# A change to a kernel

A Trainium2 kernel in Tile. Each change is traced through the code before it is run; then its result is given, and at the end why.

## The inputs

From the reference program:

~~~python
D_MODEL = 1024
BATCH = 1
SEQ = 512
DEPTH = 2
WIDTH_A = D_MODEL // 2
HEAD_DIM_A = 64
N_HEADS_A = WIDTH_A // HEAD_DIM_A
DILATED_BRANCHES = ((128, 1), (512, 4), (2048, 16))
ROPE_THETA = 10000.0
WIDTH_R = D_MODEL // 4
N_HEADS_R = 4
V_DIM_R = WIDTH_R // N_HEADS_R
QK_DIM_R = V_DIM_R // 2
RET_CHUNK = 128
WIDTH_G = D_MODEL // 4
N_HEADS_G = 4
V_DIM_G = WIDTH_G // N_HEADS_G
QK_DIM_G = V_DIM_G // 2
GLA_LOW_RANK = 16
GLA_TAU = 16.0
GLA_CHUNK = 64
MIX_WIDTH = WIDTH_A + WIDTH_R + WIDTH_G
PROJ_SIZES = (WIDTH_A, WIDTH_A, WIDTH_A,
              N_HEADS_R * QK_DIM_R, N_HEADS_R * QK_DIM_R, WIDTH_R, WIDTH_R,
              N_HEADS_G * QK_DIM_G, N_HEADS_G * QK_DIM_G, WIDTH_G, WIDTH_G, GLA_LOW_RANK)
PROJ_WIDTH = sum(PROJ_SIZES)
D_FF = 128 * ((8 * D_MODEL // 3 + 127) // 128)
CONV_WIDTH = 3
DEEPNORM_ALPHA = (2 * DEPTH) ** 0.25
DEEPNORM_BETA = (8 * DEPTH) ** -0.25
LN_EPS = 1e-5
HEAD_NORM_EPS = 1e-6
A_WIDTH = 512
A_CONV = 3
B_WIDTH = 512
def setup_inputs(seed=0):
    out = dict(first_inputs(seed))
    for name, value in second_inputs(seed + 1).items():
        if name != "x":
            out[name + "_2"] = value
    return out
def setup_inputs(seed=0):
    import zlib
    import numpy as np
    out = dict(_drawn_inputs(seed))
    spreads = {}
    factors = {'b_alpha': 5.006,
     'mix_scale': 3.635,
     'conv_b': 4.278,
     'ab_conv_b_bias_2': 5.798,
     'ab_ln_g_2': 2.968,
     'ab_ln_b_2': 7.905,
     'diff_lam_2': 2.88,
     'diff_norm_g_2': 3.28,
     'moe_br_g_2': 37.185,
     'moe_br_e_2': 21.751}
    for name, (base, spread) in spreads.items():
        noise = np.random.default_rng([zlib.crc32(name.encode()), seed]).standard_normal(out[name].shape)
        drawn = base * np.exp(spread * noise) if base else spread * noise
        out[name] = jnp.asarray(drawn.astype(out[name].dtype))
    for name, factor in factors.items():
        out[name] = (out[name] * factor).astype(out[name].dtype)
    return out
~~~

## The kernel

This version passes the check below. Parts that the changes do not touch are left out, as marked.

~~~python
import math
from contextlib import ExitStack, nullcontext
from itertools import chain
import numpy as np
import concourse.bacc as _bacc
import concourse.bass as bass
import concourse.tile as tile
from concourse import mybir
from concourse.bass_utils import run_bass_kernel_spmd
F32 = mybir.dt.float32
F32R = mybir.dt.float32r
I32 = mybir.dt.int32
# ... lines 13 to 17 left out
OP = mybir.AluOpType
AX = mybir.AxisListType
PSUM = bass.MemoryType.PSUM
DRAM = bass.MemoryType.DRAM
T = 512
D = 1024
NT = 4
KD = 8
DFF = 2816
NFF = 22
ALPHA = 4.0 ** 0.25
NEG = -1.0e30
NSLOT = 39
NRING = 10
SURE = 28
PRE = 3
OOB = 2048
RND = 12582912.0
NPT = 24
NPP = 3
NP0 = 20
NPD = 5
NPB = 2
def constants():
# ... lines 42 to 64 left out
    c["c_tri"] = np.stack([(a < b), np.ones_like(a < b)], 1).astype(f)
    c["c_iota"] = np.tile(np.arange(128, dtype=f)[None], (128, 1))
    nv = 32 + PRE
    col = np.zeros((128, 24), f)
    col[:nv, 0] = np.where(p[:nv] < PRE, 1.0, 4.0)
    col[:nv, 1] = np.where(p[:nv] < PRE, 1.0, np.where(p[:nv] < 32, 0.0, 1.0))
    col[:nv, 2] = p[:nv] >= 32
# ... lines 72 to 78 stand in the diff
    q = np.arange(nv)[:, None]
    c["c_ord"] = np.concatenate([np.tile(128.0 * (q < np.arange(32)), (1, NT)), 128.0 * (q < 32 + np.arange(PRE)),
                                 q <= np.arange(nv)], 1).astype(f)
    c["c_isscale"] = ((np.arange(48) // 8) % 3 == 1).astype(f).reshape(48, 1)
    c["c_desc"] = np.tile(np.concatenate([4.0 - np.arange(4), 32.0 - np.arange(32)]).astype(f)[None], (128, 1))
    n = np.arange(0, 2048)
    lr = np.log(np.maximum(n, 1).astype(f) / f(16)) / f(math.log(8.0))
# ... lines 86 to 93 left out
    c["c_step"] = np.arange(T, dtype=f)[None]
    c["c_eq4"] = ((p[:, None] // 32) == np.arange(4)[None, :]).astype(f)
    inv = (1.0 / (f(10000.0) ** (np.arange(0, 64, 2, dtype=f) / f(64)))).astype(f)
    ang = (np.arange(T, dtype=f)[:, None] * inv[None, :]).astype(f)
    cr, sr = np.cos(ang).T, np.sin(ang).T
    c["c_ropea"] = np.stack([np.tile(cr, (4, 1)), np.tile(np.concatenate([-sr, sr]), (2, 1))], 1).astype(f)
    inv = (1.0 / (f(10000.0) ** (np.arange(0, 32, 2, dtype=f) / f(32)))).astype(f)
    ang = (np.arange(T, dtype=f)[:, None] * inv[None, :]).astype(f)
    cr = np.concatenate([np.cos(ang).T, np.cos(ang).T])
    sr = np.concatenate([-np.sin(ang).T, np.sin(ang).T])
    c["c_roper"] = np.stack([np.tile(cr, (4, 1)), np.tile(sr, (4, 1))], 1).astype(f)
    return c
def run(gen):
    for _ in gen:
        pass
# ... lines 109 to 116 left out
def zip_run(main, bg, per, drain=True):
# ... lines 118 to 128 left out
    return bass.AP(tensor=ap_row.tensor, offset=ap_row.offset, ap=[[0, 128], [1, n]])
class Carve:
    def __init__(self, *aps):
        self.aps = [[ap, 0] for ap in aps]
    def __call__(self, shape, dt=F32):
# ... lines 134 to 137 left out
        for a in self.aps:
            if a[1] + words <= a[0].shape[1]:
                break
        v = a[0][:shape[0], a[1]:a[1] + words]
# ... lines 142 to 144 left out
        names = "abc"[:len(shape) - 1]
        if len(names) > 1:
            v = v.rearrange("p (%s) -> p %s" % (" ".join(names), " ".join(names)), **{m: d for m, d in zip(names, shape[1:])})
        return v
class Halves:
    def __init__(self, K, cols):
        self.K, self.cols = K, cols
    def load(self):
        self.w = []
        for ap in self.cols:
            raw = self.K.load(ap, [8, 256])
            self.w += [self.K.split(raw[:, :, s * 128:s * 128 + 128], [8, 128]) for s in range(2)]
    def first(self):
        K = self.K
        K.need(1)
        self.ps = []
        for i, w in enumerate(self.w):
            ps = K.mm("acc")
            K.fm_half(ps, w, 0)
            self.ps.append(ps)
            if i == 1:
                K.need(2)
        K.need(3)
    def second(self, i):
        self.K.fm_half(self.ps[i], self.w[i], 1)
        return self.ps[i]
class HybridStart:
    def __init__(self, K, l):
# ... lines 173 to 190 stand in the diff
        K.need(t)
        ts = slice(t * 128, (t + 1) * 128)
        acc = K.mm("acc")
        for k in range(KD):
            h, lo = self.w[k // 2]
            K.mm3(acc[:, :400], K.xh[:, k, ts], K.xl[:, k, ts], h[:, k % 2], lo[:, k % 2], k == 0, k == KD - 1)
        return acc
    def after(self, t):
        self.K.pend[t] = lambda: self.K.make_xT(t)
    def first(self):
        self.acc = [self.tile(t) for t in range(NT)]
class ModStart:
    def __init__(self, K, l, hv):
        self.K, self.l, self.hv = K, l, hv
        self.load, self.first = hv.load, hv.first
    def begin(self, ab, eng=None):
        self.ab = ab
        for i, p in enumerate((1, 0)):
            (eng or self.K.nc.gpsimd).dma_start(ab[:, i], bcast(self.K.mod[self.l][p], D))
    def after(self, t):
        h = self.K.modulated(t, self.ab)
        self.K.pend[t] = lambda: self.K.make_xT(t, h)
class OutProj:
    def __init__(self, K, w, order, scale=None, after=None):
        self.K, self.order, self.scale, self.after = K, order, scale, after
        self.wo = w.rearrange("(k p) n -> p k n", p=128)
        self.ws, self.acc = {}, {}
    def weights(self, i):
        K = self.K
        raw = K.load(self.wo[:, self.order[i]:self.order[i] + 2], [2, D])
        for s in range(2):
            if self.scale is not None:
                with K.tc.issue_after(self.after) if self.after else nullcontext():
                    K.nc.gpsimd.tensor_tensor(raw[:, s], raw[:, s], self.scale, op=OP.mult)
            self.ws[self.order[i] + s] = K.split(raw[:, s], [D])
    def products(self, t, ks, hfs, start, stop):
        K = self.K
        ts = slice(t * 128, (t + 1) * 128)
        for hf in hfs:
            if (t, hf) not in self.acc:
                self.acc[t, hf] = K.mm("acc" if hf else "mm")
        for k in ks:
            h, lo = self.ws[k]
# ... lines 234 to 242 left out
    def second(self, done, mid=None):
# ... lines 244 to 247 left out
        for t in range(NT):
            self.products(t, self.order[4:], (0, 1), False, True)
            done(t, [self.acc[t, hf] for hf in range(2)])
            if t > 1:
                self.K.need(t - 2)
class Final:
    def __init__(self, K):
        self.K = K
    def begin(self, ab, eng=None):
        self.g = ab[:, 0:1]
        (eng or self.K.nc.gpsimd).dma_start(self.g[:, 0], bcast(self.K.I["final_norm_g_2"], D))
        self.o = self.K.O["out"].rearrange("o (t p) d -> p (o t) d", p=128)
    def load(self):
        pass
    def after(self, t):
        self.K.nc.sync.dma_start(self.o[:, t], self.K.modulated(t, self.g))
    def first(self):
        pass
class Kern:
    def __init__(self, ctx, tc, ins, outs, upto=None):
        self.ctx, self.tc, self.nc = ctx, tc, tc.nc
        self.I, self.O, self.upto = ins, outs, upto
# ... lines 270 to 272 left out
        self.small = ctx.enter_context(tc.tile_pool(name="small", bufs=4))
        b = self.base
        self.ringt = b.tile([128, 3, 2048], F32, name="ringt")
        self.bufs = [self.ringt[:, i] for i in range(3)]
        self.rn = 0
        spt = b.tile([128, 4, 2, 1024], F32R, name="spt")
        self.sps = self.sps0 = [(spt[:, i, 0], spt[:, i, 1]) for i in range(4)]
        self.sn = self.hn = 0
        self.pend = {}
        self.x = b.tile([128, NT, D], F32, name="x")
        self.xh = b.tile([128, KD, T], F32R, name="xh")
        self.xl = b.tile([128, KD, T], F32R, name="xl")
# ... lines 285 to 291 stand in the diff
        self.stopped = False
        self.dram = ctx.enter_context(tc.tile_pool(name="dram", bufs=1, space=DRAM))
        self.mod = [self.dram.tile([6, D], F32, name="mod%d" % i) for i in range(2)]
    def const(self, name, shape, dt=F32, pool=None):
        t = (pool or self.base).tile(shape, dt, name=name)
        self.nc.scalar.dma_start(t, self.I[name])
        return t
    def act_tables(self, index):
        i = mybir.InstLoadActFuncSet(name=self.nc.get_next_instruction_name(), act_func_set_id=index, ins=[], outs=[],
                                     engine=mybir.EngineType.Activation)
        self.tc.keep_in_program_order(self.nc.scalar.add_instruction(i))
# ... lines 303 to 305 left out
    def load(self, ap, shape):
        t = self.bufs[self.rn % len(self.bufs)]
        self.rn += 1
        n = 1
        for s in shape:
            n *= s
        v = t[:, :n]
        if len(shape) == 2:
            v = v.rearrange("p (a b) -> p a b", b=shape[1])
        self.nc.sync.dma_start(v, ap)
        return v
    def split_buf(self, shape):
        n = 1
        for d in shape:
            n *= d
        self.sn += 1
        def view(t):
            v = t[:, :n]
            if len(shape) == 2:
                v = v.rearrange("p (a b) -> p a b", b=shape[1])
            elif len(shape) == 3:
# ... lines 327 to 343 stand in the diff
        m(out, lh, rl, start=False, stop=False, **kw)
        m(out, ll, rh, start=False, stop=stop, **kw)
    def fm(self, w, tag="mm"):
        ps = self.mm(tag)
        for k in range(KD):
            self.mm3(ps, w[0][:, k], w[1][:, k], self.xh[:, k], self.xl[:, k], k == 0, k == KD - 1)
        return ps
    def fm_half(self, ps, w, hf):
        ts = slice(hf * 256, hf * 256 + 256)
        for k in range(KD):
            self.mm3(ps[:, ts], w[0][:, k], w[1][:, k], self.xh[:, k, ts], self.xl[:, k, ts], k == 0, k == KD - 1, skip_group_check=True)
    def make_xT(self, t, src=None):
        nc = self.nc
        src = self.x[:, t] if src is None else src
        for hf in range(2):
            ps = self.mm("mm")
            for k in range(4):
                nc.tensor.transpose(ps[:, k * 128:(k + 1) * 128], src[:, (hf * 4 + k) * 128:(hf * 4 + k + 1) * 128], self.ident)
            v = ps.rearrange("p (k n) -> p k n", n=128)
            ks = slice(hf * 4, hf * 4 + 4)
            self.hilo(self.xh[:, ks, t * 128:(t + 1) * 128], self.xl[:, ks, t * 128:(t + 1) * 128], v)
    def layer_norm(self, t, gb, eps):
        nc = self.nc
        x = self.x[:, t]
        st = self.small.tile([128, 2, 6], F32, name="st", tag="st")
        for h in range(2):
            nc.vector.bn_stats(st[:, h], x[:, h * 512:(h + 1) * 512])
        mv = self.small.tile([128, 4], F32, name="mv", tag="mv")
# ... lines 372 to 375 left out
        nc.vector.scalar_tensor_tensor(x, x, mv[:, 0:1], gb[:, 0], op0=OP.subtract, op1=OP.mult)
# ... lines 377 to 384 left out
    def hybrid(self, l, start):
# ... lines 386 to 393 left out
        with ExitStack() as es:
            pa = es.enter_context(tc.tile_pool(name="attn", bufs=1, reuse_waits="tile"))
            wk = es.enter_context(tc.tile_pool(name="awork", bufs=2, reuse_waits="tile"))
            w_in = I["w_in"][l].rearrange("(k p) n -> p k n", p=128)
# ... lines 398 to 415 left out
            def tm_proj(c0, n, dst):
                kper = 2048 // n
                acc = [self.mm("acc") for _ in range(NT)]
                for k0 in range(0, KD, kper):
                    raw = self.load(w_in[:, k0:k0 + kper, c0:c0 + n], [kper, n])
                    for s in range(2):
                        kh = kper // 2
                        h, lo = self.split(raw[:, s * kh:(s + 1) * kh], [kh, n])
                        for t in range(NT):
                            ts = slice(t * 128, (t + 1) * 128)
                            for k in range(kh):
                                kk = k0 + s * kh + k
# ... lines 428 to 469 left out
            def blocks(c0, n, emit):
                late = None
                for cc in range(0, n, 256):
                    raw = self.load(w_in[:, :, c0 + cc:c0 + cc + 256], [8, 256])
# ... lines 474 to 487 left out
            def rope(dst, ps, which, tab):
# ... lines 489 to 491 left out
                def late():
                    p2 = self.mm()
# ... lines 494 to 560 left out
            def r_steps():
                acc = [self.mm("acc") for _ in range(2)]
                for k in range(NT):
                    n = 512 - 128 * k
                    sb = [self.mm() for _ in range(4)]
                    for h in range(4):
                        hs = slice(32 * h, 32 * h + 32)
# ... lines 568 to 570 left out
                    for h in range(4):
                        p = wk.tile([128, 512], F32, name="pp", tag="pp", bufs=4)
                        v.tensor_tensor(p[:, :n], sb[h][:, :n], c["c_decay"][:, h, :n], op=OP.mult)
                        ps.append(p)
                    yield
                    for h in range(4):
                        hh = h % 2
                        nc.tensor.matmul(acc[h // 2][64 * hh:64 * hh + 64, k * 128:], vr[:, k, 64 * h:64 * h + 64], ps[h][:, :n],
                                         start=(k == 0), stop=(k == NT - 1), skip_group_check=True)
# ... lines 580 to 586 left out
            def pair_qk(j, i):
                n = 128 * (i + 1)
                qs = slice(i * 128, i * 128 + 128)
                sb = [self.mm() for _ in range(2)]
                for a in range(2):
                    r = slice(64 * a, 64 * a + 64)
                    nc.tensor.matmul(sb[a][:, :n], qa[j][r, qs], ka[j][r, :n], start=True, stop=True, tile_position=(64 * a, 0))
                ps = []
                for a in range(2):
                    p = wk.tile([128, 512], F32, name="pp", tag="pp", bufs=4)
                    sm = self.small.tile([128, 4], F32, name="sm", tag="sm", bufs=8)
                    v.tensor_tensor_reduce(p[:, :n], sb[a][:, :n], c["c_lnc"][:, 512 - n:], 1.0, -3.0e38,
                                           op0=OP.add, op1=OP.max, accum_out=sm[:, 0:1])
                    v.tensor_scalar(sm[:, 1:2], sm[:, 0:1], -0.125, None, op0=OP.mult)
                    sc.activation(p[:, :n], p[:, :n], AF.Exp, bias=sm[:, 1:2], scale=0.125, accum_out=sm[:, 2:3])
                    v.reciprocal(sm[:, 3:4], sm[:, 2:3])
                    v.tensor_scalar(p[:, :n], p[:, :n], sm[:, 3:4], None, op0=OP.mult)
                    ps.append(p)
                return ps
            def pair_pv(j, i, ps, po):
                n = 128 * (i + 1)
                qs = slice(i * 128, i * 128 + 128)
                for a in range(2):
                    pt = self.mm("acc")
                    for k in range(i + 1):
                        nc.tensor.transpose(pt[:, k * 128:k * 128 + 128], ps[a][:, k * 128:k * 128 + 128], self.ident)
                    ptb = wk.tile([128, 512], F32, name="pt", tag="pt", bufs=2)
                    sc.activation(ptb[:, :n], pt[:, :n], AF.Copy)
                    ps[a] = ptb
                for k in range(i + 1):
                    for a in range(2):
                        h = 2 * j + a
                        nc.tensor.matmul(po[64 * a:64 * a + 64, qs], va[:, k, 64 * h:64 * h + 64], ps[a][:, k * 128:k * 128 + 128],
                                         start=(i == 0 and k == 0), stop=(i == NT - 1 and k == i), skip_group_check=True)
                if i == NT - 1:
                    sc.activation(yr[:, j], po, AF.Copy)
            def a_steps():
                prev, po = None, None
                pend = []
                for j in range(4):
                    for i in range(NT):
# ... lines 628 to 633 left out
                        if j and i == 0:
                            pend.append(head_norm(j - 1))
# ... lines 636 to 651 left out
                def f(i, ps):
                    z = att[:, base - 4 + i]
                    sc.activation(z, ps, AF.Silu)
                    v.tensor_tensor(yr[:, base + i], yr[:, base + i], z, op=OP.mult)
# ... lines 656 to 666 left out
    def ffn(self, l, nxt):
        nc, tc, I = self.nc, self.tc, self.I
        v, sc, gp = nc.vector, nc.scalar, nc.gpsimd
        with ExitStack() as es:
            pf = es.enter_context(tc.tile_pool(name="ffn", bufs=1, reuse_waits="tile"))
            wk = es.enter_context(tc.tile_pool(name="fwork", bufs=2, reuse_waits="tile"))
            ext = pf.tile([128, 4, 2, 1024], F32R, name="fsplit")
            ext = [(ext[:, i, 0], ext[:, i, 1]) for i in range(4)]
# ... lines 675 to 727 left out
            def ada(cb):
                acc = wk.tile([128, 512], F32, name="ada", tag="ada", bufs=2)
                for k0 in (0, 4):
                    raw = wk.tile([128, 4, 512], F32, name="adaw", tag="adaw", bufs=2)
# ... lines 732 to 760 left out
            def down_weights(grp):
                ws, nk = [], len(grp)
                for hf in range(2):
                    raw = self.load(wd[:, grp[0]:grp[0] + nk, hf * 512:hf * 512 + 512], [nk, 512])
# ... lines 765 to 788 left out
            for gi, grp in enumerate(groups):
                last = gi == len(groups) - 1
# ... lines 791 to 829 left out
    def modulated(self, t, ab):
# ... lines 831 to 833 left out
        junk = self.junk[self.hn % len(self.junk)] if early else h
# ... lines 835 to 849 left out
    def transposed_rows(self, pool, aps, n, name):
        nc = self.nc
        res = []
        for i, ap in enumerate(aps):
            r, w = ap.shape
            raw = pool.tile([r, w], F32, name="%sr%d" % (name, i))
# ... lines 856 to 866 left out
    def conv_mixers(self, start):
        nc, tc, I = self.nc, self.tc, self.I
        v, sc, gp = nc.vector, nc.scalar, nc.gpsimd
        gp.dma_start(self.g, bcast(self.mod[0][2], D))
        with ExitStack() as es:
            pa = es.enter_context(tc.tile_pool(name="cm", bufs=1, reuse_waits="tile"))
            wk = es.enter_context(tc.tile_pool(name="cwork", bufs=2, reuse_waits="tile"))
# ... lines 874 to 887 left out
            w_in = I["ab_w_in_2"][0].rearrange("(k p) n -> p k n", p=128)
# ... lines 889 to 924 left out
            def ahead():
                n = len(ws)
                if n % 2 == 0 and len(raws) < len(chunks):
                    c0 = chunks[len(raws)][0]
# ... lines 929 to 931 left out
            with tc.manual_schedule(engines={getattr(mybir.EngineType, n) for n in ("PE", "DVE", "Activation", "Pool")}):
                c0 = chunks[0][0]
# ... lines 934 to 960 left out
                for j in range(4):
                    self.hilo(self.xh[:, j], self.xl[:, j], ya[:, j])
# ... lines 963 to 973 left out
            for j in range(4):
                v.tensor_tensor(u[:, j], u[:, j], ps, op=OP.subtract)
# ... lines 976 to 980 left out
            r = wk.tile([128, 512], F32, name="v", tag="v", bufs=1)
# ... lines 982 to 984 left out
            for j in range(4):
                v.tensor_tensor(u[:, j], u[:, j], r, op=OP.mult)
                sc.activation(u[:, j], u[:, j], AF.Silu, scale=vt[:, 4 + j:5 + j], bias=vt[:, 8 + j:9 + j])
                self.hilo(self.xh[:, 4 + j], self.xl[:, 4 + j], u[:, j])
        return op
    def moe(self, l, op, nxt):
        nc, tc, I = self.nc, self.tc, self.I
# ... lines 992 to 1003 stand in the diff
            ext = [pa.tile([128, 2048], F32, name="mring%d" % i) for i in range(NRING)]
# ... lines 1005 to 1011 stand in the diff
            W = {}
            regs = {}
            srcs = ((I["moe_w_gate_2"], 4, 512), (I["moe_w_up_2"], 4, 512), (I["moe_w_down_2"], 2, 1024))
            seq = [(0, 0, ch) for ch in range(2)]
            for s in range(NSLOT):
                near = ((0, 1), (1, 0), (0, 2)) if s + 1 < SURE else ((0, 1), (0, 2), (1, 0))
                seq += [(s + d, w, ch) for d, w in near if s + d < NSLOT for ch in range(2)]
            place = {c: n for n, c in enumerate(seq)}
            def load_chunk(n):
                if n >= len(seq):
                    return
                s, w, ch = seq[n]
                if s < PRE:
                    e, kw = slice(s, s + 1), {}
                else:
                    if (s, blk[0]) not in regs:
                        regs[s, blk[0]] = nc.sync.value_load(ei[0:1, s:s + 1], min_val=0, max_val=31)
                    e, kw = ds(regs[s, blk[0]], 1), {"cond": nb[0] > s}
                w, kk, m = srcs[w]
                src = w[l:l + 1, e].rearrange("o e (k p) n -> p (o e k) n", p=128)
                dst = bufs[n % RD].rearrange("p (a b) -> p a b", b=m)
                nc.sync.dma_start(dst, src[:, ch * kk:ch * kk + kk], **kw)
                W[n] = dst
            nb, blk = [None], [0]
            c = {}
            for n, sh in (("c_tri", [128, 2, 128]), ("c_iota", [128, 128]), ("c_col", [128, 24]), ("c_desc", [128, 36]), ("c_ord", [32 + PRE, 160 + 2 * PRE])):
                c[n] = new(sh)
                gp.dma_start(c[n], I[n])
            wr = new([128, KD, 36])
            gp.dma_start(wr[:, :, :4], I["moe_wr_g_2"][l].rearrange("(k p) n -> p k n", p=128))
            gp.dma_start(wr[:, :, 4:], I["moe_wr_e_2"][l].rearrange("(k p) n -> p k n", p=128))
            br = new([128, 36])
            gp.dma_start(br[:, :4], bcast(I["moe_br_g_2"][l], 4))
            gp.dma_start(br[:, 4:], bcast(I["moe_br_e_2"][l], 32))
            wrs = aT.rearrange("p a b c -> p (a b c)")[:, :KD * 72].rearrange("p (k n) -> p k n", n=72)
            self.hilo(wrs[:, :, :36], wrs[:, :, 36:], wr)
# ... lines 1048 to 1128 left out
            nc.tensor.matmul(p4, trib[:, 0], m34[:, :, :32], start=True, stop=False, skip_group_check=True)
            for u in range(1, NT):
                nc.tensor.matmul(p4[:, u:], trib[:, 1], m34[:, :NT - u, :32], start=False, stop=False, skip_group_check=True)
# ... lines 1132 to 1134 left out
            cc = new([128, 2])
            v.tensor_scalar(cc[:nv, 0:1], pc[:nv, 0:1], 63.5, 1.0 / 128, op0=OP.add, op1=OP.mult)
            v.tensor_scalar(cc[:nv, 0:1], cc[:nv, 0:1], RND, RND, op0=OP.add, op1=OP.subtract)
            v.tensor_scalar(cc[:nv, 0:1], cc[:nv, 0:1], c["c_col"][:nv, 0:1], c["c_col"][:nv, 1:2], op0=OP.min, op1=OP.max)
            nbk = new([nv, 128], BF16)
            v.tensor_scalar(nbk, c["c_tri"][:nv, 1], cc[:nv, 0:1], c["c_col"][:nv, 2:3], op0=OP.mult, op1=OP.subtract)
            nc.tensor.matmul(pr[:, :128], nbk, ordb[:, :128], start=False, stop=True, skip_group_check=True)
            ps = self.mm()
            nc.tensor.matmul(ps[:, :PRE], nbk, ordb[:, 128:128 + PRE], start=True, stop=True, skip_group_check=True)
            nc.tensor.matmul(ps[:nv, 4:5], ordb[:, 128 + PRE:], nbk[:, 0:1], start=False, stop=True, skip_group_check=True)
            thr = c["c_col"][:, 20:20 + PRE]
            ex = new([128, PRE])
            mk = new([128, NT, PRE])
            full = [128, NT, PRE]
            v.tensor_tensor(mk, p4[:, :, :PRE], thr[:, None, :].to_broadcast(full), op=OP.is_ge)
            v.tensor_tensor(ex, ps[:, :PRE], thr, op=OP.subtract)
            v.tensor_tensor(mk, mk, ex[:, None, :].to_broadcast(full), op=OP.mult)
            v.tensor_tensor(p4[:, :, :PRE], p4[:, :, :PRE], mk, op=OP.add)
            ge = new([nv, 40], BF16)
            v.tensor_scalar(ge, c["c_iota"][:nv, :40], ps[:nv, 4:5], None, op0=OP.is_ge)
            pi = self.mm()
            nc.tensor.matmul(pi[0:1, :40], dlb, ge, start=True, stop=True, skip_group_check=True)
            nc.tensor.matmul(pi[0:1, 40:41], nbk[:, 0:1], trib[:nv, 1, 0:1], start=False, stop=True, skip_group_check=True)
            od = new([128, 2, NT, 32])
            v.tensor_tensor(od, oh, p4[:, None].to_broadcast([128, 2, NT, 32]), op=OP.mult)
            d8 = new([128, 3, 8])
            v.tensor_reduce(d8[:, 0].rearrange("p (j t) -> p j t", t=NT), od, axis=AX.X, op=OP.add)
            v.tensor_scalar(d8[:, 1], d8[:, 0], -63.5, 1.0 / 128, op0=OP.add, op1=OP.mult)
            v.tensor_scalar(d8[:, 1], d8[:, 1], RND, RND, op0=OP.add, op1=OP.subtract)
            v.scalar_tensor_tensor(d8[:, 2], d8[:, 1], -128.0, d8[:, 0], op0=OP.mult, op1=OP.add)
            ei = pa.tile([1, 41], I32, name="ei")
# ... lines 1166 to 1187 stand in the diff
                g8 = gt.rearrange("p j t o -> p (j t) o")
                gp3 = new([128, 3, 8, 1], BF16)
                for a in range(3):
                    v.tensor_copy(gp3[:, a], g8)
                    if a < 2:
                        v.tensor_tensor(g8, g8, gp3[:, a], op=OP.subtract)
                    v.tensor_tensor(B[:, :, 2 + a], eq, gp3[:, a].to_broadcast(b40), op=OP.mult)
                ps = self.mm()
                for i in range(8):
                    for a in range(3):
                        nc.tensor.matmul(ps[:, :40], A[:, i], B[:, i, 2 + a], start=(i + a == 0), stop=(i == 7 and a == 2))
# ... lines 1199 to 1209 stand in the diff
            def turn(s):
                xgh, xgl = rows(s)
# ... lines 1212 to 1218 stand in the diff
            accs = [self.mm("acc") for _ in range(4)]
            used = [0]
            def bank():
                used[0] += 1
                return accs[used[0] % 4]
            def product(ps, s, w, ch):
# ... lines 1225 to 1231 stand in the diff
                load_chunk(n + RD)
            def gate(s, ch):
                if ch == 0:
                    G[s] = bank()
                product(G[s], s, 0, ch)
            def compute(s):
                if s >= SURE:
                    turn(s)
                    if s + 1 < NSLOT:
                        gather(s + 1)
                    for ch in range(2):
                        gate(s, ch)
                up = bank()
                for ch in range(2):
                    product(up, s, 1, ch)
                sc.activation(sg, G[s], AF.Silu)
                v.tensor_tensor(sg, sg, up, op=OP.mult)
                more = s + 1 < SURE
                if more:
                    turn(s + 1)
                    gather(s + 2)
                    gate(s + 1, 0)
                ps = self.mm("mm")
                for k in range(4):
                    nc.tensor.transpose(ps[:, k * 128:k * 128 + 128], sg[:, k * 128:k * 128 + 128], self.ident)
                self.hilo(ah, al, ps.rearrange("p (k n) -> p k n", n=128))
                if more:
                    gate(s + 1, 1)
                py = [bank() for _ in range(2)]
                for k in range(4):
                    n = place[s, 2, k // 2]
                    h, lo = self.split(W[n][:, k % 2], [D])
                    if k % 2:
                        load_chunk(n + RD)
                    for hf in range(2):
                        cs = slice(hf * 512, hf * 512 + 512)
                        self.mm3(py[hf], ah[:, k], al[:, k], h[:, cs], lo[:, cs], k == 0, k == 3)
# ... lines 1269 to 1289 stand in the diff
                blk[0] = s + 1
                with tc.If(nb[0] > s):
                    compute(s)
                    if s + 1 < NSLOT:
# ... lines 1294 to 1308 stand in the diff
            for t in range(NT):
                for j in range(2):
                    eng = v if j or not t else gp
                    eng.tensor_tensor(self.x[:, t], self.x[:, t], idle[t][:, j * D:j * D + D], op=OP.add)
                nxt.after(t)
                if t > 1:
# ... lines 1315 to 1317 left out
    def debug_begin(self, s):
        with self.tc.tile_pool(name="dbg", bufs=1) as pool:
            t = pool.tile([128, 3, D], F32, name="dbgt")
            self.hbufs, self.junk = [t[:, 2]], None
            s.begin(t[:, :2])
            s.load()
# ... lines 1324 to 1330 left out
    def bias_tables(self, posk):
        nc, tc, I = self.nc, self.tc, self.I
        v = nc.vector
        out = self.dram.tile([12, T, T], F32, name="bias")
        with ExitStack() as es:
            pa = es.enter_context(tc.tile_pool(name="bt", bufs=1))
            wk = es.enter_context(tc.tile_pool(name="btw", bufs=2))
            rb = pa.tile([128, 2, 12], F32, name="rb")
            src = I["rel_bias_2"]
            v.memset(rb, 0.0)
            for a in range(4):
                nc.scalar.dma_start(rb[32 * a:32 * a + 32, 0], src)
                nc.scalar.dma_start(rb[32 * a + 1:32 * a + 32, 1], src[:31])
            v.tensor_tensor(rb[:, 0], rb[:, 0], rb[:, 1], op=OP.subtract)
# ... lines 1345 to 1376 left out
    def near_tables(self):
        nc = self.nc
        out = self.dram.tile([12, 128, 640], F32, name="wtab")
        with self.tc.tile_pool(name="nt", bufs=1) as pa:
# ... lines 1381 to 1412 left out
    def attn_mixers(self, start):
        nc, tc, I = self.nc, self.tc, self.I
        v, sc, gp = nc.vector, nc.scalar, nc.gpsimd
        li = 0.8 - 0.6 * math.exp(-0.3)
        with ExitStack() as es:
# ... lines 1418 to 1428 left out
            w_in = I["cd_w_in_2"][0].rearrange("(k p) n -> p k n", p=128)
# ... lines 1430 to 1443 left out
            raw = self.load(w_in[:, :, 1792:1832], [8, 40])
            h, lo = self.split_buf([8, 128])
# ... lines 1446 to 1470 left out
    def attn_core(self, general, w_in, qi, ki, wi, identb, la, dg, on):
        nc, tc, I = self.nc, self.tc, self.I
        v, sc, gp = nc.vector, nc.scalar, nc.gpsimd
        nm = "amg" if general else "amf"
        with ExitStack() as es:
# ... lines 1476 to 1491 left out
            pa = es.enter_context(tc.tile_pool(name=nm, bufs=1))
            wk = es.enter_context(tc.tile_pool(name=nm + "w", bufs=2))
# ... lines 1494 to 1496 left out
            def blocks(c0, n, dst):
                for i in range(0, n, 2):
                    raw = self.load(w_in[:, :, c0 + i * 128:c0 + i * 128 + 256], [8, 256])
# ... lines 1500 to 1503 left out
            def tokens(c0, dst):
                acc = [self.mm("acc") for _ in range(NT)]
                for k0 in (0, 4):
                    raw = self.load(w_in[:, k0:k0 + 4, c0:c0 + 512], [4, 512])
                    for s in range(2):
                        h, lo = self.split(raw[:, 2 * s:2 * s + 2], [2, 512])
                        for t in range(NT):
                            ts = slice(t * 128, t * 128 + 128)
                            for k in range(2):
                                kk = k0 + 2 * s + k
# ... lines 1514 to 1556 left out
            def selection():
# ... lines 1558 to 1561 left out
                else:
                    tops = []
                    for t in range(1, NT):
                        tops.append((yield from indexer(t)))
# ... lines 1566 to 1571 left out
            def table(m):
                if not general and m < len(turn):
                    b = wk.tile([128, 512], F32, name="bt", tag="bt", bufs=2 if general else 4)
                    w = wtab[turn[m]]
                    gp.dma_start(b, bass.AP(tensor=w.tensor, offset=w.offset + 127, ap=[[639, 128], [1, 512]]))
                    tab[turn[m]] = b
            def bias_rows(h, t):
                if not general:
                    return tab[h][:, 512 - extent(t):]
                b = wk.tile([128, 512], F32, name="bt", tag="bt", bufs=2 if general else 4)
                gp.dma_start(b, bias[h, t * 128:t * 128 + 128])
                return b
            def scores(j, t):
                n = extent(t)
                isC, jj = j > 3, j % 4
                ts = slice(t * 128, t * 128 + 128)
# ... lines 1588 to 1590 left out
                for a in range(2):
                    r = slice(64 * a, 64 * a + 64)
                    nc.tensor.matmul(sb[a][:, :n], q_[r, jj, ts], k_[r, jj, :n], start=True, stop=mask is None, tile_position=(64 * a, 0))
                if mask is not None:
                    for a in range(2):
                        nc.tensor.matmul(sb[a][:, :n], identb, mask[:, t, :n], start=False, stop=True)
                ps = []
                bt = [bias_rows(h, t) for h in heads[j]]
                for a in range(2):
                    p = wk.tile([128, 512], F32, name="pp", tag="pp", bufs=4)
                    sm = self.small.tile([128, 4], F32, name="sm", tag="sm", bufs=8)
                    v.tensor_tensor_reduce(p[:, :n], sb[a][:, :n], bt[a if isC else 0], -0.125, 3.0e38, op0=OP.add, op1=OP.min,
                                           accum_out=sm[:, 0:1])
                    sc.activation(p[:, :n], p[:, :n], AF.Exp, bias=sm[:, 0:1], scale=-1.0, accum_out=sm[:, 1:2])
                    v.reciprocal(sm[:, 2:3], sm[:, 1:2])
                    ps.append((p, sm))
                if isC:
                    res = []
                    for p, sm in ps:
                        dgn = wk.tile([128, 128], F32, name="dgn", tag="dgn", bufs=4)
                        v.tensor_scalar(dgn, self.ident, sm[:, 2:3], None, op0=OP.mult)
                        res.append((p, dgn))
                    return res
                (p1, s1), (p2, s2) = ps
                v.tensor_scalar(s2[:, 3:4], s2[:, 2:3], la[:, 3:4], None, op0=OP.mult)
                v.tensor_scalar(p1[:, :n], p1[:, :n], s1[:, 2:3], None, op0=OP.mult)
                v.scalar_tensor_tensor(p1[:, :n], p2[:, :n], s2[:, 3:4], p1[:, :n], op0=OP.mult, op1=OP.add)
                return [(p1, None)]
            def values(j, t, ps, po):
                n = extent(t)
                isC, jj = j > 3, j % 4
                ts = slice(t * 128, t * 128 + 128)
                pts = []
                for p, dgn in ps:
                    pt = self.mm("acc")
                    for k in range(n // 128):
                        ks = slice(k * 128, k * 128 + 128)
                        if dgn is None:
                            nc.tensor.transpose(pt[:, ks], p[:, ks], self.ident)
                        else:
                            nc.tensor.matmul(pt[:, ks], p[:, ks], dgn, start=(k == 0), stop=True, skip_group_check=True)
                    ptb = wk.tile([128, 512], F32, name="pt", tag="pt")
                    sc.activation(ptb[:, :n], pt[:, :n], AF.Copy)
                    pts.append(ptb)
                for k in range(n // 128):
                    kw = dict(start=(t == 0 and k == 0), stop=(t == NT - 1 and k == n // 128 - 1), skip_group_check=True)
                    for a, ptb in enumerate(pts):
# ... lines 1638 to 1707 left out
def emit(ctx, tc, ins, outs, upto=None, start=None):
    K = Kern(ctx, tc, ins, outs, upto)
# ... lines 1710 to 1743 left out
def kernel(**inputs):
# ... lines 1745 to 1747 left out
    ins, feed = {}, {}
    for n, a in arrays.items():
        t = "in_%s_dram" % n
        ins[n] = nc.dram_tensor(t, a.shape, mybir.dt.from_np(a.dtype), kind="ExternalInput").ap()
# ... lines 1752 to 1758 left out
~~~

## The check

Each version is built for the chip and then run in the instruction-level simulator with its race detector on. The run must end, and the outputs must be finite and agree with the reference within bounds. A version can fail by a data race, a semaphore race, a deadlock, NaN or inf, wrong values, a read of memory that it has not written, or a refusal by the build. The simulator fills memory that was never written with NaN and refuses most reads of bytes that still belong to an earlier tile. Tile gives a tile its slot at its first write; tiles of one tag take their slots in the order in which the code first writes them, while other ready work may be reordered; a deadlock over slots is found when the kernel is built.

## Change 1, to the kernel above

~~~diff
--- before.py
+++ after.py
@@ -72,7 +72,7 @@
     col[:nv, 3] = np.append(np.diff(np.append(np.arange(32), np.arange(PRE))), 0)
     for jj in range(2):
         for t in range(NT):
-            col[:, 4 + NT * jj + t] = (jj * T + t * 128 + p) // 8 - OOB // 8
+            col[:, 4 + NT * jj + t] = (t * 128 + p) // 8 - OOB // 8
             col[:, 12 + NT * jj + t] = p % 8
     col[:, 20:20 + PRE] = 128.0 * (np.arange(PRE) + 1)
     c["c_col"] = col
@@ -173,18 +173,19 @@
         self.K, self.l = K, l
         self.w_in = K.I["w_in"][l].rearrange("(k p) n -> p k n", p=128)
     def begin(self, ab=None):
-        self.wag = self.K.wag
-        self.K.nc.gpsimd.dma_start(self.wag, self.w_in[:, :, 3072:3088])
+        pass
     def load(self):
         K = self.K
         self.w = []
         for hf in range(2):
-            raw = K.load(self.w_in[:, hf * 4:hf * 4 + 4, 2432:2816], [4, 384])
+            ks = slice(hf * 4, hf * 4 + 4)
+            raw = K.load(self.w_in[:, ks, 2432:2816], [4, 384])
+            wag = K.bufs[(K.rn - 1) % 3][:, 1536:1600].rearrange("p (k n) -> p k n", n=16)
+            K.nc.sync.dma_start(wag, self.w_in[:, ks, 3072:3088])
             for q in range(2):
-                kk = hf * 4 + q * 2
                 h, lo = K.split_buf([2, 400])
                 K.hilo(h[:, :, :384], lo[:, :, :384], raw[:, q * 2:q * 2 + 2])
-                K.hilo(h[:, :, 384:], lo[:, :, 384:], self.wag[:, kk:kk + 2])
+                K.hilo(h[:, :, 384:], lo[:, :, 384:], wag[:, q * 2:q * 2 + 2])
                 self.w.append((h, lo))
     def tile(self, t):
         K = self.K
@@ -285,7 +286,6 @@
         self.ident = self.const("c_ident", [128, 128])
         self.ones = b.tile([128, 1], F32, name="ones")
         nc.vector.memset(self.ones, 1.0)
-        self.wag = b.tile([128, 8, 16], F32, name="wag")
         self.eps = b.tile([128, 1], F32, name="eps")
         nc.vector.memset(self.eps, 1e-6)
         self.cond = b.tile([128, KD], F32, name="cond")
@@ -327,17 +327,17 @@
                 v = v.rearrange("p (a b c) -> p a b c", b=shape[1], c=shape[2])
             return v
         return tuple(view(t) for t in self.sps[self.sn % len(self.sps)])
-    def split(self, src, shape):
+    def split(self, src, shape, eng=None):
         h, l = self.split_buf(shape)
-        self.hilo(h, l, src)
+        self.hilo(h, l, src, eng)
         return h, l
     def need(self, t):
         for u in range(t + 1):
             if u in self.pend:
                 self.pend.pop(u)()
-    def hilo(self, h, l, src):
+    def hilo(self, h, l, src, eng=None):
         self.nc.scalar.activation(h, src, AF.Copy)
-        self.nc.vector.tensor_tensor(l, src, h.bitcast(F32), op=OP.subtract)
+        (eng or self.nc.vector).tensor_tensor(l, src, h.bitcast(F32), op=OP.subtract)
     def mm3(self, out, lh, ll, rh, rl, start, stop, **kw):
         m = self.nc.tensor.matmul
         m(out, lh, rh, start=start, stop=False, **kw)
@@ -992,12 +992,12 @@
         ds = bass.ds
         v, sc = nc.vector, nc.scalar
         hrow = self.dram.tile([T, D], F32, name="hrow%d" % l)
-        yrow = self.dram.tile([2 * T, D], F32, name="yrow%d" % l)
+        yrow = self.dram.tile([NSLOT * 128, D], F32, name="yrow%d" % l)
         with ExitStack() as es:
             pa = es.enter_context(tc.tile_pool(name="moe", bufs=1, reuse_waits="tile"))
             gp = nc.gpsimd
             g = self.g
-            xg, y = pa.tile([128, D], F32, name="xg"), pa.tile([128, D], F32, name="y")
+            xg, y = pa.tile([64, 2, D], F32, name="xg"), pa.tile([128, D], F32, name="y")
             sg = pa.tile([128, 512], F32, name="sg")
             aT = pa.tile([128, 2, 4, 128], F32R, name="aT")
             ah, al = aT[:, 0], aT[:, 1]
@@ -1005,7 +1005,7 @@
             bufs = ext[:-4] + self.bufs + [ext[-4], ext[-3], ext[-1], ext[-2]]
             RD = len(bufs)
             ab = ext[-4].rearrange("p (a b) -> p a b", b=D)
-            self.hbufs, self.junk = [ext[-3][:, :D], ext[-3][:, D:], xg], [y]
+            self.hbufs, self.junk = [ext[-3][:, :D], ext[-3][:, D:], y], [sg.bitcast(BF16)]
             new = Carve(*ext[-2:])
             for i, p in enumerate((4, 3)):
                 gp.dma_start(ab[:, i], bcast(self.mod[l][p], D))
@@ -1166,22 +1166,30 @@
             v.tensor_copy(ei, pi[0:1, :41])
             A = new([128, 8, 128], BF16)
             B = new([128, 8, 5, 40], BF16)
-            eq = new([128, 8, 40])
+            eq = new([128, 8, 40], BF16)
             b40 = [128, 8, 40]
             v.tensor_tensor(eq, c["c_iota"][:, None, :40].to_broadcast(b40), d8[:, 1, :, None].to_broadcast(b40), op=OP.is_equal)
             v.tensor_tensor(A, c["c_iota"][:, None].to_broadcast([128, 8, 128]), d8[:, 2, :, None].to_broadcast([128, 8, 128]), op=OP.is_equal)
             for a in range(2):
                 v.tensor_tensor(B[:, :, a], eq, c["c_col"][:, 4 + 8 * a:12 + 8 * a, None].to_broadcast(b40), op=OP.mult)
             ps = self.mm()
+            for a in range(2):
+                for i in range(8):
+                    nc.tensor.matmul(ps[:64, 128 * a:128 * a + 80], A[:, i, 64 * a:64 * a + 64], B[:, i, :2].rearrange("p a b -> p (a b)"),
+                                     start=(i + a == 0), stop=(i == 7), skip_group_check=True)
+            p2 = ps[:64, :256].rearrange("p (a n) -> p a n", n=128)
+            ci = pa.tile([64, 2, 40], I32, name="ci")
+            cf = new([64, 2, 40])
+            v.tensor_scalar(cf, p2[:, :, :40], 8.0, float(OOB), op0=OP.mult, op1=OP.add)
+            v.tensor_tensor(ci, p2[:, :, 40:80], cf, op=OP.add)
+            up8 = new([128, 8], BF16)
+            v.tensor_scalar(up8, d8[:, 2], 64.0, None, op0=OP.is_ge)
             for i in range(8):
-                nc.tensor.matmul(ps[:, :80], A[:, i], B[:, i, :2].rearrange("p a b -> p (a b)"), start=(i == 0), stop=(i == 7))
-            ci = pa.tile([128, 2, 40], I32, name="ci")
-            cf = pa.tile([128, 40], F32, name="cf")
-            v.tensor_scalar(cf, ps[:, :40], 8.0, float(OOB), op0=OP.mult, op1=OP.add)
-            v.tensor_tensor(ci[:, 0], ps[:, 40:80], cf, op=OP.add)
-            v.tensor_scalar(ci[:, 1], ci[:, 0], OOB + T - 1, None, op0=OP.bitwise_and)
-            ci0 = new([128, 1], I32)
-            last = v.tensor_copy(ci0, ci[:, 1, 0:1]).ins
+                nc.tensor.matmul(ps[0:1, 256:296], up8[:, i:i + 1], eq[:, i], start=False, stop=(i == 7), skip_group_check=True)
+            eu = pa.tile([1, 40], I32, name="eu")
+            v.tensor_copy(eu, ps[0:1, 256:296])
+            di = pa.tile([128, 8], I32, name="di")
+            v.tensor_copy(di, d8[:, 0])
             gs = pa.tile([128, 40], F32, name="gs")
             def weights():
                 gates()
@@ -1199,11 +1207,17 @@
                 v.tensor_copy(gs, ps[:, :40])
             nb[0] = nc.values_load(ei[0:1, 40:41], min_val=0, max_val=NSLOT)
             gp.memset(xg, 0.0)
-            scats = []
+            upper = {}
+            def halves(s, f):
+                f(0)
+                if (s, blk[0]) not in upper:
+                    upper[s, blk[0]] = gp.value_load(eu[0:1, s:s + 1], min_val=0, max_val=64)
+                with tc.If(upper[s, blk[0]] > 0):
+                    f(1)
             def gather(s):
-                gp.indirect_dma_start(out=xg, out_offset=None, in_=hrow[:, :],
-                                      in_offset=bass.IndirectOffsetOnAxis(ap=ci[:, 1, s:s + 1] if s else ci0, axis=0),
-                                      bounds_check=T - 1, oob_is_err=False)
+                halves(s, lambda a: gp.indirect_dma_start(
+                    out=xg[:, a], out_offset=None, in_=hrow[:, :], in_offset=bass.IndirectOffsetOnAxis(ap=ci[:, a, s:s + 1], axis=0),
+                    bounds_check=T - 1, oob_is_err=False))
             def rows(s):
                 b4 = slice((s % 2) * 128, (s % 2) * 128 + 128)
                 return self.xh[:, :, b4], self.xl[:, :, b4]
@@ -1212,7 +1226,9 @@
                 for hf in range(2):
                     ps = self.mm("mm")
                     for k in range(4):
-                        nc.tensor.transpose(ps[:, k * 128:k * 128 + 128], xg[:, (hf * 4 + k) * 128:(hf * 4 + k) * 128 + 128], self.ident)
+                        for a in range(2):
+                            c0 = k * 128 + 64 * a
+                            nc.tensor.transpose(ps[:, c0:c0 + 64], xg[:, a, (hf * 4 + k) * 128:(hf * 4 + k) * 128 + 128], self.ident[:64, :64])
                     pv = ps.rearrange("p (k n) -> p k n", n=128)
                     self.hilo(xgh[:, hf * 4:hf * 4 + 4], xgl[:, hf * 4:hf * 4 + 4], pv)
             G = {}
@@ -1225,7 +1241,7 @@
                 xgh, xgl = rows(s)
                 n = place[s, w, ch]
                 for q in range(2):
-                    h, lo = self.split(W[n][:, 2 * q:2 * q + 2], [2, 512])
+                    h, lo = self.split(W[n][:, 2 * q:2 * q + 2], [2, 512], None)
                     for k in range(2):
                         kk = 4 * ch + 2 * q + k
                         self.mm3(ps, xgh[:, kk], xgl[:, kk], h[:, k], lo[:, k], kk == 0, kk == KD - 1)
@@ -1269,21 +1285,16 @@
                 for hf in range(2):
                     cs = slice(hf * 512, hf * 512 + 512)
                     v.scalar_tensor_tensor(y[:, cs], py[hf], gs[:, s:s + 1], g[:, cs], op0=OP.mult, op1=OP.mult)
-                i = gp.indirect_dma_start(out=yrow[:, :], out_offset=bass.IndirectOffsetOnAxis(ap=ci[:, 0, s:s + 1], axis=0),
-                                          in_=y, in_offset=None, bounds_check=2 * T - 1, oob_is_err=False)
-                for o in scats:
-                    tc.declare_no_dep(i.ins, o.ins, reason="distinct rows")
-                scats.append(i)
+                halves(s, lambda a: gp.dma_start(yrow[s * 128 + 64 * a:s * 128 + 64 * a + 64], y[64 * a:64 * a + 64]))
             es.enter_context(tc.manual_schedule(engines={mybir.EngineType.PE}))
+            weights()
             gather(0)
+            for n in range(RD - 2, RD):
+                load_chunk(n)
             turn(0)
             gather(1)
-            with tc.issue_after(last):
-                for ch in range(2):
-                    gate(0, ch)
-                weights()
-            for n in range(RD - 2, RD):
-                load_chunk(n)
+            for ch in range(2):
+                gate(0, ch)
             for s in range(SURE):
                 compute(s)
             def rest(s):
@@ -1294,15 +1305,16 @@
                         rest(s + 1)
             rest(SURE)
             for b in accs:
-                v.tensor_copy(cf[0:1, 0:1], b[0:1, 0:1])
+                v.tensor_copy(gs[0:1, 0:1], b[0:1, 0:1])
             used = {place[SURE - 1, w, ch] % RD for w in range(3) for ch in range(2)}
             idle = [b for i, b in enumerate(bufs) if i not in used and not 6 <= i < 9]
             self.rn = min(i for i in range(3) if 6 + i not in used)
             self.hbufs, self.junk, self.hn = [b[:, :D] for b in idle[:NT]], [b[:, D:] for b in idle[:NT]], 0
-            self.act_tables(3)
             for t in range(NT):
                 for j in range(2):
-                    nc.sync.dma_start(idle[t][:, j * D:j * D + D], yrow[j * T + t * 128:j * T + (t + 1) * 128])
+                    gp.indirect_dma_start(out=idle[t][:, j * D:j * D + D], out_offset=None, in_=yrow[:, :],
+                                          in_offset=bass.IndirectOffsetOnAxis(ap=di[:, 4 * j + t:4 * j + t + 1], axis=0),
+                                          bounds_check=NSLOT * 128 - 1, oob_is_err=False)
                 if t == 0:
                     nxt.begin(idle[NT].rearrange("p (a b) -> p a b", b=D), nc.sync)
             nxt.load()
~~~

### Trace

1. The diff, hunk by hunk.
- `c_col[:, 4+NT*jj+t]` drops `jj*T`; it now encodes the token index only.
- `HybridStart`: `wag` moves from its own tile into columns 1536:1600 of the ring buffer just loaded.
- `self.wag` is removed.
- `split` and `hilo` take an optional `eng`, always None here.
- `yrow` becomes [39·128, 1024] in slot order.
- `xg` becomes [64, 2, 1024].
- `hbufs[2]` becomes `y`; `junk` becomes `sg.bitcast(BF16)`.
- `eq` becomes BF16; the index matmul splits into two 64-partition groups in one bank; `ci`, `cf` become [64, 2, 40]; `up8`, `eu`, `di` are new; `ci0`, `last` go.
- `halves` is new: half 1 runs under `tc.If(upper > 0)`; `gather` uses it.
- `turn` transposes 64-partition halves.
- The `split` call in `product` passes None.
- The scatter to `yrow` becomes plain stores through `halves`; `weights()` and two `load_chunk` calls move; `issue_after` and `declare_no_dep` go.
- The dummy read of `accs` writes `gs`; `act_tables(3)` goes; the final loads become indirect gathers by `di`.

2. `c_col`. For t=0, p=0: 0 − 256 = −256; t=3, p=127: 511//8 − 256 = −193. Both are exact in bf16. `cf = 8·x + 2048` plus `p % 8` gives 0 and 8·(−193)+2048+7 = 511. An empty position sums to 0 and gives 2048 > `bounds_check=T - 1`, so it is skipped. The removed `bitwise_and` only folded `jj*T` away, which the constant no longer carries.

3. `wag`. `K.load` raises `rn`, so `(K.rn - 1) % 3` is the buffer just filled, provided `K.bufs` is the three `ringt` views set in `__init__`. `raw` takes 4·384 = 1536 words; `wag` takes 4·16 = 64 words at 1536:1600, within 2048. `wag[:, q*2:q*2+2]` is k = hf·4 + 2q onward, the old `kk`. The DMA and both `hilo` reads touch `ringt`, so Tile draws the read-after-write edges.

4. `junk`. `sg` is [128, 512] F32, viewed as 1024 BF16 columns, the width D of the old `y`. `y`, now `hbufs[2]`, is written by `compute` only after routing. The body of `modulated` is left out.

5. The index bank. Group a=0 writes `ps[:64, 0:80]` with `start` at i=0; group a=1 writes `ps[:64, 128:208]` with no start. Does the second group add onto stale data? The Trainium skill, "PSUM — Partial Sum Buffer", states that the first `first_mm` clears the bits of the whole bank on the quadrants written, so a later group in disjoint columns overwrites at its first matmul. Quadrants 0 and 1 are cleared here; a=1 overwrites, then accumulates. The count row `ps[0:1, 256:296]` lies in quadrant 0 with clear bits and does the same. `p2[:, :, :40]` and `p2[:, :, 40:80]` read columns 0:80 and 128:208 only, all written. `skip_group_check=True` is on every one. `v.tensor_tensor(ci, p2, cf)` has one PSUM input.

6. `eu` against its bound. `d8[:, 0]` is slot·128 + position; for 319: (319 − 63.5)/128 = 1.996 rounds to 2, position 63, `up8` = 0. For 320: 2.004 rounds to 2, position 64, `up8` = 1. `eu[s]` counts pairs at positions 64..127 of slot s, at most 64, which matches `max_val=64`.

7. `xg` and `turn`. `gp.memset(xg, 0.0)` covers both halves before `gather(0)`. With `eu[s]` = 0, `xg[:, 1]` keeps zeros or an earlier slot's finite rows. Those rows get gate `gs` = 0, since `A` has no one at those positions for the pairs of slot s, and are not stored. The transpose of [64, 128] gives [128, 64] at c0 = k·128 + 64a: k=0 gives 0 and 64, k=3 gives 384 and 448..511, all 512 columns. FP32 transposes do not accumulate across disjoint columns, and the identity slice [:64, :64] fits the 64 input partitions.

8. Register cache. The key is `(s, blk[0])`. In the unconditional part blk = 0: `gather(s)` loads the register, the store of slot s reuses it. `gather(s + 2)` for s = 26 loads (28, 0). In `rest(28)` blk = 29: `gather(29)` loads (29, 29), the store loads (28, 29). In `rest(29)` blk = 30 forces new loads, so no register crosses into a block where its load was skipped. For s = 38 no gather follows and `eu[0, 38]` is inside 40 columns.

9. The condition of the new `tc.If`. The passing code makes its block condition with `nc.values_load`, while `halves` uses `gp.value_load`, a value on GpSimd alone. Is that enough? The body is a single GpSimd DMA, so the only instruction to skip sits on the engine that holds the value. An If block is scheduled as one unit, and later readers, such as the PE transposes of `xg[:, 1]`, depend on it. How the builder treats a one-engine condition and its semaphore counts on the skipped path is not printed, and the Trainium skill does not say. The printed lines show no contradiction; this remains a possible refusal, not a shown one.

10. `yrow` order. Slot s stores rows s·128..+63 always, and +64..+127 when `eu[s]` > 0. The gather index `di[:, 4j+t]` is `d8[:, 0]` in (j t) order, matching `rearrange("p (j t) -> p j t", t=NT)`. A pair at position ≥ 64 makes `eu` positive, so its row is stored. A pair in slot ≥ 28 has `nb > s`, as the old scatter required. The largest row is 38·128+127 = 4991 = `bounds_check`. Every row addressed is written. Rows of skipped halves and slots stay unwritten inside the declared source `yrow[:, :]`, yet no index names them. The Trainium skill, "DMA: Bandwidth & Descriptors", warns that one queue does not order a read after a write; here `yrow` is a DRAM pool tile and the gather names all of it, so Tile makes it depend on every store. The next slot's write to `y` depends on both store halves in the same way.

11. Reordering. `weights()` writes `gs` before `compute(0)` reads it; its `ps` is read by `tensor_copy(gs, ...)` before `turn(0)` takes new banks. `load_chunk(RD-2)` and `RD-1` target `ext[-1]`, `ext[-2]`, the Carve area holding `A`, `B`, `eq`, `cf`, `d8`, `up8`. All their readers are now traced earlier; `ci`, `eu`, `di`, `gs` are separate `pa` tiles and survive. With RD = 13, chunks 11 and 12 belong to slots below PRE or use `ei`, already written. `gate(0, ·)` then loads chunks 13 and 14 in order.

12. Small removals. The dummy write to `gs[0, 0]` follows the last read of `gs` and carries data from banks already written. `act_tables(3)` is a preload; the Trainium skill, "ScalarE: Activation LUTs", states that the compiler back end places a load before each activation that needs one.

13. Space per partition. `xg` +4096 B, `ci` unchanged, `cf` −160, `eu` +160, `di` +32, `wag` −512: about +3.6 KB. The total cannot be formed from the printed lines. Carve use shrinks by 640 B for `eq` and grows by 336 B.

14. Weighing. No fault is certain on the printed lines. Possible ones, in order met: a build refusal over the GpSimd-only `tc.If` or SBUF space, then a complaint about unwritten `yrow` rows. The riskiest new access is the final gather from `yrow`, closed by `v.tensor_scalar(up8, d8[:, 2], 64.0, None, op0=OP.is_ge)`, which stores an upper half whenever any index points into it. The forecast is a pass, with refusal by the build as the main alternative.

Verdict before the run: it passes the check (chance of passing: 57 in 100).

### Result

The version was refused by the build.

~~~text
ValueError: Not enough space for pool "moe" with 98.84375 kb per partition, max_allocated=0 in MemoryType.SB. There was 98.625 kb per partition left
  Pool allocated at kernel.py:997
  line 1767, in kernel: with ExitStack() as ctx:
~~~

## Trying a fix

Pool "moe" asks for 98.84375 kb and 98.625 kb is left: 0.21875 kb, or 224 bytes, too much. With sizes rounded up to 32 bytes, the printed tiles give that request exactly: `mring` 81920, `xg` 8192, `y` and `aT` 4096 each, `sg` 2048, `ci` 320, `ei` 192, `eu` and `gs` 160 each, `di` 32. The change's `xg = pa.tile([64, 2, D]...)` adds 4096, and `eu` and `di` add 192, against 160 saved by `cf`; losing `wag` frees only 512. A repair must save 224 bytes that last through the slots, so the Carve area will not do. `ci` now fills only partitions 0 to 63. The one-row `ei` and `eu` can use its partition 64, saving 320 bytes and leaving the half-slot layout alone.

~~~diff
--- before.py
+++ after.py
@@ -1163,5 +1163,6 @@
             v.tensor_scalar(d8[:, 1], d8[:, 1], RND, RND, op0=OP.add, op1=OP.subtract)
             v.scalar_tensor_tensor(d8[:, 2], d8[:, 1], -128.0, d8[:, 0], op0=OP.mult, op1=OP.add)
-            ei = pa.tile([1, 41], I32, name="ei")
+            idx = pa.tile([128, 2, 41], I32, name="ci")
+            ei = idx[64:65, 0]
             v.tensor_copy(ei, pi[0:1, :41])
             A = new([128, 8, 128], BF16)
@@ -1179,5 +1180,5 @@
                                      start=(i + a == 0), stop=(i == 7), skip_group_check=True)
             p2 = ps[:64, :256].rearrange("p (a n) -> p a n", n=128)
-            ci = pa.tile([64, 2, 40], I32, name="ci")
+            ci = idx[:64, :, :40]
             cf = new([64, 2, 40])
             v.tensor_scalar(cf, p2[:, :, :40], 8.0, float(OOB), op0=OP.mult, op1=OP.add)
@@ -1187,5 +1188,5 @@
             for i in range(8):
                 nc.tensor.matmul(ps[0:1, 256:296], up8[:, i:i + 1], eq[:, i], start=False, stop=(i == 7), skip_group_check=True)
-            eu = pa.tile([1, 40], I32, name="eu")
+            eu = idx[64:65, 1, :40]
             v.tensor_copy(eu, ps[0:1, 256:296])
             di = pa.tile([128, 8], I32, name="di")
~~~

The shared tile takes 352 bytes in place of 672, so the pool should ask for 98.53125 kb and leave 96 bytes. The three views are disjoint and keep their shapes and partition 64 is a quadrant start. New risks are the register loads from partition 64 and copies from PSUM partition 0 to it. The larger risk is a hidden second fault: the GpSimd-only `tc.If`, or unwritten `yrow` rows in the final gather. A pass is somewhat more likely than not. Chance of passing: 60 in 100.

The patched version passed the check.

The pass confirms that the space shortage was the only fault the check meets. It also clears the two risks the forecast named, the GpSimd-only `tc.If` and the unwritten `yrow` rows, and the loads from partition 64, for the check alone, since the patched version was not run on a chip. The patch cures the fault, adds no ordering and gives up no part of the change. Partitions 64 to 127 of `xg` lie idle and offered another home for the rows.

## Why change 1 failed

The rule comes from the message: a pool must fit the SBUF left beside the pools already alive, and a tile costs its padded bytes per partition whatever number of partitions it names. Before the change `xg` was [128, D], which took half as much per partition. The pool then came to 97088 B with likely 3392 B spare; the net growth of 3616 B, `wag` included, passed that margin.

On a chip. The build refuses this version, so no program exists and nothing reaches a chip.

The trace in hindsight. Step 13 counted the growth correctly, "about +3.6 KB", then stopped at "The total cannot be formed from the printed lines." The forecast of a pass then rested on an unchecked margin. Every `pa.tile` of the pool was printed. The other side was nearly printed too: `ringt`, `spt`, `x`, `xh`, `xl` take 106496 B, `ident`, `ones`, `eps`, `cond` 608 B, the `st`, `mv`, `sm` slots 640 B, and `self.g`, filled with D floats, likely 4096 B. From the roughly 208 KiB usable that the Trainium skill, "SBUF — State Buffer", gives, 212992 − 111840 leaves 101152 B, already 64 B less than the pool's 101216 B; the build had 160 B less still.

Step 14 ranked the GpSimd-only `tc.If` of step 9 alongside space. The patched version keeps `halves` and the final `yrow` gather of step 10 unchanged and passed, so neither was a fault for the check.

To carry over. When a tile is reshaped to fewer partitions and more columns, its cost is the bytes per partition, so [64, 2, D] costs twice [128, D]. In a kernel whose pools nearly fill SBUF, add up that pool and all pools alive beside it in padded bytes against about 208 KiB rather than counting the growth alone.
